# A change to a kernel

A Trainium2 kernel in Tile for eight cores. Each change is traced through the code before it is run; then its result is given, and at the end why.

## The inputs

From the reference program:

~~~python
D_MODEL = 1024
BATCH = 1
SEQ = 1024
DEPTH = 1
DEC_BATCH = 1
DEC_SEQ = 256
PAST_LEN = 128
N_META = 16
ATTN_WIDTH = 512
HYENA_WIDTH = D_MODEL - ATTN_WIDTH
N_HEADS = 4
QK_NOPE = 128
QK_ROPE = 64
V_HEAD = ATTN_WIDTH // N_HEADS
Q_LORA = 256
KV_LORA = 128
ROPE_BASE = 10000.0
Q_BLOCK = 128
HYENA_ORDER = 2
SHORT_CONV = 3
FILTER_EMB = 33
FILTER_BANDS = (FILTER_EMB - 1) // 2
FILTER_HIDDEN = 64
N_FILTERS = HYENA_ORDER * 2 * HYENA_WIDTH
DECAY_TARGET = 1e-2
FAST_DECAY_PCT = 0.3
SLOW_DECAY_PCT = 1.5
D_FF = 4 * D_MODEL
NORM_EPS = 1e-6
IN_COLS = Q_LORA + KV_LORA + QK_ROPE + (HYENA_ORDER + 1) * HYENA_WIDTH
kernel_name = "hymba_mla_hyena_encoder"
~~~

The reference program's inputs, by name, type and shape, before any split over the cores:

~~~text
x_prompt: bfloat16 [1, 1024, 1024]
x_sample: bfloat16 [1, 256, 1024]
meta_tokens: bfloat16 [16, 1024]
pre_mix_g: bfloat16 [1, 1024]
w_in: bfloat16 [1, 1024, 1984]
q_norm_g: bfloat16 [1, 256]
w_uq: bfloat16 [1, 256, 768]
kv_norm_g: bfloat16 [1, 128]
w_ukv: bfloat16 [1, 128, 1024]
conv_w: bfloat16 [1, 3, 1536]
f_w1: bfloat16 [1, 33, 64]
f_b1: bfloat16 [1, 64]
f_freq: bfloat16 [1, 64]
f_w2: bfloat16 [1, 64, 64]
f_b2: bfloat16 [1, 64]
f_w3: bfloat16 [1, 64, 2048]
f_decay: bfloat16 [1, 2048]
hy_bias: bfloat16 [1, 2, 512]
attn_out_g: bfloat16 [1, 512]
hy_out_g: bfloat16 [1, 512]
w_o: bfloat16 [1, 1024, 1024]
post_mix_g: bfloat16 [1, 1024]
pre_mlp_g: bfloat16 [1, 1024]
w_ff1: bfloat16 [1, 1024, 4096]
w_ff2: bfloat16 [1, 4096, 1024]
post_mlp_g: bfloat16 [1, 1024]
~~~

## The kernel

This version passes the check below. Parts that the changes do not touch are left out, as marked.

~~~python
import numpy as np
from concourse import mybir
import concourse.bass as bass
from concourse.replica_groups import get_cc_xor_peer_info
F32, BF, F16 = mybir.dt.float32, mybir.dt.bfloat16, mybir.dt.float16
ACT = mybir.ActivationFunctionType
OP = mybir.AluOpType
AX = mybir.AxisListType
GROUP = [list(range(8))]
EPS = 1e-6
LP, LS = 1040, 272
TP, NTP, TS, NTS = 106, 5, 72, 2
WP, WS = TP * NTP, TS * NTS
HC = WP // 2
CU = WP + 2 + WS + 2
SOFF = WP + 2
SB_ = 1045
SIZES = {
    'wu': (3072, 0, 6),
    'hjs': (1024, 8, 8),
    'hjp': (1024, 8, 8),
    'xo1': (2048, 0, 0),
# ... lines 23 to 100 left out
    'kss': (512, 2, 7),
    'PT': (8192, 2, 7),
    'PTm': (1024, 2, 7),
    'sm': (160, 2, 7),
    'mxm': (16, 2, 7),
    'smeta': (256, 2, 7),
    'Pt0': (4160, 2, 7),
    'Pt1': (2080, 0, -1),
    'cx': (1024, 2, 7),
    'oS': (2560, 0, -1),
    'qas': (256, 2, 7),
    'qrs': (256, 2, 7),
    'Ps': (544, 2, 7),
    'PTs': (768, 2, 7),
    'cxs': (256, 2, 7),
    'sqo': (1280, 0, -1),
    'ro': (640, 2, 7),
    'mx': (2560, 2, 9),
# ... lines 119 to 140 left out
    'hbA': (1024, 9, 9),
    'hbB': (1024, 9, 9),
    'hbS': (512, 9, 9),
    'zgA': (2048, 11, 12),
    'zgB': (2048, 11, 12),
    'zgS': (1024, 11, 12),
    'oA': (1024, 11, 12),
    'oB': (1024, 11, 12),
    'oSm': (512, 11, 12),
    'gA': (8192, 10, 12),
    'gB': (8192, 10, 12),
    'gS': (4096, 10, 12),
    'dgc': (2304, 1, 6),
    'hid': (10240, 10, 11),
}
INSIDE = {'wqr': ('PT', 0), 'wukT': ('PT', 2048), 'qn': ('PT', 3072), 'qt': ('PT', 4352), 'Pt1': ('Pt0', 2080), 'oS': ('Pt0', 0), 'sqo': ('Pt0', 2560)}
def _plan():
    placed, offs = [], {}
    for nm, (n, a, b) in sorted(SIZES.items(), key=lambda kv: (-(kv[1][2] - kv[1][1] >= 6), -kv[1][0])):
        if nm in INSIDE:
            continue
        n = (n + 31) // 32 * 32
        cands = sorted([0] + [o + m for o, m, _, _ in placed])
        for o in cands:
            if all(o + n <= o2 or o2 + m2 <= o or b < a2 or b2 < a for o2, m2, a2, b2 in placed):
                break
        placed.append((o, n, a, b))
        offs[nm] = o
    for nm, (host, o) in INSIDE.items():
        offs[nm] = offs[host] + o
    return offs
def input_shard_spec():
    every = ("core_a", "core_b", "hbm")
    return {"x_prompt": (None, every, None), "x_sample": (None, every, None), "hy_bias": (None, None, every)}
def _dft(L, T, nt, rows):
    W, H = T * nt, L // 2
# ... lines 177 to 188 left out
    for m in (ci, si):
        m[H:] = 0
    out = np.zeros((6, rows, nt, W), np.float16)
    for q, m in enumerate((ce, se, co, so, ci, si)):
        out[q, :T] = m.reshape(nt, T, W).transpose(1, 0, 2)
    return out
def _feats(L, pos):
    t = np.clip(pos, 0, None) / (L - 1.0)
    w = 2.0 * np.pi * pos / L
    f = np.linspace(1e-4, 15, 16)[:, None]
    return np.concatenate([t[None], np.cos(f * w[None]), -np.sin(f * w[None])], 0)
def _tables():
# ... lines 201 to 205 left out
    for L, T, nt, o in ((LP, TP, NTP, 0), (LS, TS, NTS, 5)):
# ... lines 207 to 212 left out
    e64 = np.eye(64)
    fold = np.block([[e64, e64], [e64, -e64]])
    dup = np.block([[e64, e64], [e64, e64]])
    mats = np.concatenate([eye, -eye, fold, dup], 1).astype(np.float16)
    inv = 1.0 / (10000.0 ** (np.arange(0, 64, 2) / 64.0))
    rope = np.zeros((8, 128, 176), np.float32)
    for r in range(8):
        pos = np.concatenate([16 + 128 * r + np.arange(128), 16 + 32 * r + np.arange(32), np.arange(16)])
        ang = pos[None, :] * inv[:, None]
        c, s = np.cos(ang), np.sin(ang)
        rope[r] = np.concatenate([c, c, -s, s], 0)
    q = np.arange(128)
    pats = np.concatenate([(q[:, None] % m == q[None, :] % m) for m in (64, 32)], 1).astype(np.float32)
    return feats, tv, mats, rope, pats
ORDER = (
    "ks k0 hs hp u1 la wt u0 at ta u2 k1 mi u2 la la la hp la la u2 u2 u2 la u0 hp u0 u2 u0 at ta ta ta "
    "ta u1 hs hs hp hp ta at ta ta ta ta ta u0 ks at ta at at ta ta k0 k0 hp hp at hp ta ks ks ks ks hs "
    "ks hs hp hs hp hp hs hs u0 hs hp hp at at at h3 h0 h0 hs hs h0 h0 h0 hs hs h1 wt h2 k1 hs at at hs "
    "hs h1 at at at h1 h1 u1 h2 h2 h2 u1 k1 hp hp h2 hp h1 h3 h3 hp hp h3 h3 u1 hp at hp hp at u1 wt wt "
    "wt hs at hs hs hs at w3 at w3 mi mi mi "
).split()
def _span(a):
    (ps, pn), rest = a.ap[0], a.ap[1:]
    p0, f0 = divmod(a.offset, ps) if ps else (0, a.offset)
    lo = f0 + sum(min(0, st * (n - 1)) for st, n in rest)
    hi = f0 + sum(max(0, st * (n - 1)) for st, n in rest) + 1
    return p0, p0 + pn, lo, hi
class _Model:
    def __init__(self):
        self.clk = {"pe": 0.0, "act": 0.0, "dve": 0.0, "pool": 0.0}
        self.writes, self.reads, self.avail, self.slots = {}, {}, {}, {}
        self.last = 0.0
        self.owner = {}
    def slot(self, kind, n, name):
        self.owner[name] = {}
        q = self.slots.setdefault(kind, [])
        if len(q) >= n:
            self.avail[name] = self.released(q[-n])
        q.append(name)
    def released(self, name):
        return max([r[4] for r in self.reads.get(name, [])] + [w[4] for w in self.writes.get(name, [])] + [0.0])
    def free(self, kind, n):
        q = self.slots.get(kind, [])
        return self.released(q[-n]) if len(q) >= n else 0.0
    def land(self, a, t):
        self.writes.setdefault(a.name, []).append((*_span(a), t, "dma"))
    def psum_owner(self, eng, ins, t):
        for a in ins:
            if a.name in self.owner:
                for who, e in self.owner[a.name].items():
                    if who != eng:
                        t = max(t, e + 0.13)
        return t
    def run(self, eng, outs, ins, cost):
        t = self.clk[eng]
        for group, tables in ((ins, (self.writes,)), (outs, (self.writes, self.reads))):
            for a in group:
                p0, p1, lo, hi = _span(a)
                t = max(t, self.avail.get(a.name, 0.0))
                for table in tables:
                    for q0, q1, l2, h2, e, who in table.get(a.name, ()):
                        if q0 < p1 and p0 < q1 and l2 < hi and lo < h2:
                            t = max(t, e + (0.0 if who == eng == "pe" else 0.12 if who == eng else 0.15))
        if eng != "pe":
# ... lines 277 to 284 left out
        for a in outs:
            sp = _span(a)
            inside = lambda r: sp[0] <= r[0] and r[1] <= sp[1] and sp[2] <= r[2] and r[3] <= sp[3]
            for table in (self.writes, self.reads):
                table[a.name] = [r for r in table.get(a.name, ()) if not inside(r)]
            self.writes[a.name].append((*sp, end, eng))
        if eng != "pe":
            self.last = max(self.last, end)
        return end
class _Engine:
    MODELLED = {"matmul", "activation", "copy", "mul", "tensor_copy", "tensor_tensor", "tensor_scalar", "scalar_tensor_tensor", "tensor_reduce", "reciprocal", "memset"}
    def __init__(self, real, name, model):
        self.real, self.nm, self.model = real, name, model
    def __getattr__(self, op):
# ... lines 299 to 301 left out
        def call(*args, **kw):
            aps = [a for a in args if isinstance(a, bass.AP)]
            outs, ins = aps[:1], aps[1:]
            for k_, a in kw.items():
                if isinstance(a, bass.AP):
                    (outs if k_ in ("out", "accum_out") else ins).append(a)
# ... lines 308 to 315 left out
            elif self.nm == "act":
                cost = (0.05 if op in ("copy", "mul") else 0.16) + 0.00083 * cols + (0.09 if len(outs) > 1 else 0)
            else:
                wide = any(a.dtype == F32 for a in outs + ins if a.ap[1:] and int(np.prod([n for st, n in a.ap[1:]])) > 1)
                cost = (0.06 if cols > 4 else 0.12) + cols * (0.00105 if wide else 0.00053)
                if self.nm == "pool":
                    cost = 0.1 + cols * (0.0014 if op != "tensor_scalar" else 0.0037)
            self.model.run(self.nm, outs, ins, cost)
            return f(*args, **kw)
        return call
def kernel(tc, ins, outs):
    nc = tc.nc
    feats_np, tv_np, mats_np, rope_np, pats_np = _tables()
    d_dp = nc.inline_tensor(_dft(LP, TP, NTP, 112), name="dft_p")
    d_ds = nc.inline_tensor(np.ascontiguousarray(_dft(LS, TS, NTS, 80).transpose(1, 0, 2, 3)), name="dft_s")
    d_feats = nc.inline_tensor(feats_np, name="feats_c")
    d_tv = nc.inline_tensor(tv_np, name="tv_c")
    d_mats = nc.inline_tensor(mats_np, name="mats_c")
    d_rope = nc.inline_tensor(rope_np, name="rope_c")
    d_pats = nc.inline_tensor(pats_np, name="pats_c")
    sync = nc.sync
    model = _Model()
    act, dve, pool, pe = (_Engine(e, n_, model) for e, n_ in ((nc.scalar, "act"), (nc.vector, "dve"), (nc.gpsimd, "pool"), (nc.tensor, "pe")))
    def mm(out, lhsT, rhs, start=True, stop=True, skip=False):
        return pe.matmul(out, lhsT, rhs, start=start, stop=stop, skip_group_check=skip)
    from contextlib import ExitStack
    es = ExitStack()
    with es:
# ... lines 344 to 349 left out
        rl = es.enter_context(tc.sbuf_pool(name="rl", bufs=3))
        ps1 = es.enter_context(tc.psum_pool(name="ps1", bufs=4))
        ps2 = es.enter_context(tc.psum_pool(name="ps2", bufs=2))
        big = es.enter_context(tc.sbuf_pool(name="big", bufs=1))
        offs = _plan()
        made = {}
        def TL(shape, dt, name, first=True):
            if name in made:
                return made[name]
            n = (2 if dt != F32 else 4) * int(np.prod(shape[1:]))
            assert n <= SIZES[name][0], (name, n)
            made[name] = big.tile(shape, dt, name=name, tag=name, offset=offs[name])
            return made[name]
        pending = {}
        def bank():
            q = model.slots.get("b", [])
            if len(q) >= 4 and q[-4] in pending:
                pending[q[-4]]()
            t = ps1.tile([128, 512], F32, name="bk", tag="bk")
            model.slot("b", 4, t[:].name)
            return t
        def dbl():
            t = ps2.tile([128, 2, 512], F32, name="db", tag="db")
            model.slot("d", 2, t[:].name)
            return t
        SYNC_DEP = mybir.DependencyInfo(mybir.DependencyClass.Sync, mybir.DependencyReason.DATA)
        chain = []
        def after(inst, other):
            tc.add_manual_dep(inst.ins, other.ins.name, SYNC_DEP, reason="load order")
        def bulk(out, in_, gate=None):
            i_ = sync.dma_start(out=out, in_=in_)
            if len(chain) >= 3:
                after(i_, chain[-3])
            if gate is not None:
                after(i_, gate)
            chain.append(i_)
            return i_
        mats = cst.tile([128, 512], F16, name="mats")
        I16, NI16, FM, DUP = (mats[:, 128 * i:128 * (i + 1)] for i in range(4))
        ones = cst.tile([128, 512], BF, name="ones")
        dve.memset(ones[:], 1.0)
        epsT = cst.tile([128, 1], F32, name="epsT")
# ... lines 392 to 397 left out
        vecB = TL([11, 128], BF, name="vecB")
        vecC = TL([32, 128], BF, name="vecC")
        tv = TL([128, 21], F32, name="tv")
        ft = TL([33, 2, WP + WS], F16, name="ft")
# ... lines 402 to 408 left out
        vrow = {}
        def rows(q, tile_, base, lst):
            rowi = 0
            for nm, n in lst:
                q.dma_start(out=tile_[rowi:rowi + n, :], in_=ins[nm][0].rearrange("(k p) -> k p", p=128))
                vrow[nm] = base + rowi
                rowi += n
        sync.dma_start(out=xo1[:], in_=ins["x_prompt"][0, :, :])
        act.dma_start(out=mats[:], in_=d_mats[:, :])
        rows(act, vecA, 0, (("pre_mix_g", 8),))
        dve.memset(fw2[:], 0.0)
        sync.dma_start(out=xo2[0:32, :], in_=ins["x_sample"][0, :, :])
        sync.dma_start(out=xo2[32:48, :], in_=ins["meta_tokens"][:, :])
        def load_wc(hf):
            sync.dma_start(out=wc[:, hf:hf + 4, 0:448], in_=ins["w_in"][0, hf * 128:(hf + 4) * 128, 0:448].rearrange("(k p) c -> p k c", p=128))
        load_wc(0)
        pid = sync.partition_id()
        sync.dma_start(out=dcr[:], in_=ins["f_decay"][:, :].rearrange("k (q c) -> k q c", q=4)[:, :, bass.ds(pid * 64, 64)])
        def load_wu(g):
            sync.dma_start(out=wu[:, :, g, :],
                           in_=ins["w_in"][0, :, 448 + 512 * g:448 + 512 * (g + 1)].rearrange("(k p) c -> p k c", p=128)[:, :, bass.ds(pid * 64, 64)])
# ... lines 430 to 434 left out
        vrow["conv"], vrow["hyb"] = 11, 20
        def strips(gate):
            cw = ins["conv_w"][0].rearrange("j (g c) -> j g c", g=3)
            after(sync.dma_start(out=vecB[0:9, 0:64], in_=ins["conv_w"][0].rearrange("j (g c) -> (j g) c", g=3)[:, bass.ds(pid * 64, 64)]), gate)
            for j in range(3):
                sync.dma_start(out=vecB[3 * j:3 * j + 3, 64:128], in_=cw[2 - j, :, bass.ds(pid * 64, 64)])
            sync.dma_start(out=vecB[9:11, :].rearrange("o (r c) -> o r c", r=2), in_=ins["hy_bias"][0].unsqueeze(1).to_broadcast([2, 2, 64]))
            load_wu(0)
            for hf in (0, 64):
                sync.dma_start(out=fw3[hf:hf + 64, :, :],
                               in_=ins["f_w3"][0].rearrange("k (q c) -> k q c", q=4)[:, :, bass.ds(pid * 64, 64)])
            load_wu(1)
            sync.dma_start(out=rope[:], in_=d_rope[bass.ds(pid, 1), :, :].rearrange("a p c -> (a p) c"))
        def pool_loads():
            for i, nm in enumerate(("f_b1", "f_freq", "f_b2")):
                pool.dma_start(out=vecF[i:i + 1, :].rearrange("p (r c) -> p r c", r=2), in_=ins[nm][:, :].unsqueeze(1).to_broadcast([1, 2, 64]))
            pool.dma_start(out=ft[:], in_=d_feats[:, :, :])
        vrow["q_norm_g"], vrow["kv_norm_g"] = 8, 10
        vt = cst.tile([128, 64], F32, name="vt")
        vtF = cst.tile([128, 4], F32, name="vtF")
        def flip(dst, src, n):
            b_ = bank()
            mm(b_[:, 0:n], src[:, :], I16[0:n, 0:n])
            dve.tensor_copy(dst, b_[:, 0:n])
        def V(nm, i=0, n=1):
            return vt[:, vrow[nm] + i:vrow[nm] + i + n]
        def warm(n):
            b_ = bank()
            for _ in range(n):
                mm(b_[:, :], ones[:, 0:128], ones[:, :])
        def colnorm(dst, sq_parts, n, dim):
            b_ = bank()
            for i, sp in enumerate(sq_parts):
                mm(b_[:, 0:n], ones[:, 0:128], sp, start=i == 0, stop=i == len(sq_parts) - 1)
            ms = rot_ln.tile([128, 176], F32, name="lg")
            act.activation(ms[:, 0:n], b_[:, 0:n], ACT.Ln, scale=1.0 / dim, bias=epsT[:, 0:1])
            act.activation(dst, ms[:, 0:n], ACT.Exp, scale=-0.5)
        def rstd(dst, src, P, dim):
            ms = rot.tile([128, 1], F32, name="ms")
            act.activation(ms[0:P, :], src, ACT.Ln, scale=1.0 / dim, bias=epsT[0:P, 0:1])
            act.activation(dst, ms[0:P, :], ACT.Exp, scale=-0.5)
        def adv(gen, n=1):
            for _ in range(n):
                if next(gen, gen) is gen:
                    return False
            return True
        streams, names = [], {}
        flags = {}
        def busy(eng, d):
            pass
        kinds = {}
        def named(nm, gen):
            names[id(gen)] = nm
            return gen
        def uses(kind, gen):
            kinds[id(gen)] = kind
            return gen
        def run_streams():
            for o in ORDER:
                if o[0] == "w" and o[1:].isdigit():
                    warm(int(o[1:]))
                    continue
                g_ = next(g_ for g_ in streams if names[id(g_)] == o)
                next(g_, None)
            for g_ in list(streams):
                assert next(g_, None) is None, names[id(g_)]
        TABLES = "natural_log_exp_and_others"
        act.preload_act_table_set(TABLES)
        scr = cst.tile([128, 8, 8], BF, name="scr")
# ... lines 504 to 512 left out
        CF = WP + WS
        MAGIC = 12582912.0
        fpar = cst.tile([128, 3], F32, name="fpar")
# ... lines 516 to 524 left out
        def xnorm(xt, P):
            junk = rot.tile([128, 1024], BF, name="junk")
            ss = rot.tile([128, 1], F32, name="ss")
            act.activation(junk[0:P, :], xt[0:P, :], ACT.Square, accum_out=ss[0:P, :])
            rs = rot.tile([128, 1], F32, name="rs")
            rstd(rs[0:P, :], ss[0:P, :], P, 1024)
            return rs
        def xscale(xt, P, c0, rs):
            dg = rot.tile([128, 128], F16, name="dg")
            dve.tensor_scalar(dg[0:P, 0:P], I16[0:P, 0:P], rs[0:P, :], None, OP.mult)
            for kk in range(2):
                b = bank()
                for k in range(4):
                    mm(b[:, k * P:(k + 1) * P], xt[0:P, (kk * 4 + k) * 128:(kk * 4 + k + 1) * 128], dg[0:P, 0:P])
                i_ = dve.tensor_tensor(aown[:, kk * 4:kk * 4 + 4, c0:c0 + P], b[:, 0:4 * P].rearrange("p (k t) -> p k t", k=4),
                                       V("pre_mix_g", kk * 4, 4).unsqueeze(2).to_broadcast([128, 4, P]), OP.mult)
            return i_
# ... lines 542 to 552 left out
        def decay(dst, T, o, i):
            for ab in range(2):
                bias = tv[0:T, 14 + o + i:15 + o + i] if ab else 0.0
                act.activation(dst[:, i, ab, :], adc[0:T, :], ACT.Exp, scale=tv[0:T, 7 * ab + o + i:7 * ab + o + i + 1], bias=bias)
# ... lines 557 to 567 left out
        def wrap_in(pieces, bias):
            for pt, lo, n in pieces:
                act.activation(fy[:, lo:lo + n], pt, ACT.Identity, scale=fpar[:, 0:1], bias=bias)
        def wrap():
            dve.tensor_scalar(fr[:], fy[:], MAGIC, MAGIC, OP.add, OP.subtract)
            dve.tensor_tensor(fy[:], fy[:], fr[:], OP.subtract)
# ... lines 574 to 606 left out
        act.preload_act_table_set(TABLES)
        model.clk["act"] += 1.28
        sq1 = TL([128, 2, 160], BF, name="sq1")
        act.activation(sq1[:].rearrange("p m t -> p (m t)"), cq[:, 0:320], ACT.Square)
        cc.wait_inc(cc.sems[0], n1, acquire=[aTp])
        cc.wait_inc(cc.sems[1], n2, acquire=[aTs])
        model.land(aTp, 13.0)
        model.land(aTs, 14.6)
        rq = TL([128, 160], F32, name="rq")
        rk = TL([128, 176], F32, name="rk")
# ... lines 617 to 620 left out
        pats = cst.tile([128, 256], F32, name="pats")
        def latents():
            yield "at", 14.0
            flip(vt[:, 8:11], vecK, 3)
            flip(vt[:, 11:22], vecB, 11)
            colnorm(rk[:], [sq2[:]], 176, 128)
            for q in (2, 5, 8):
                dve.tensor_scalar(dgc[:, q, :], I16, V("conv", q), None, OP.mult)
            flags["dgc2"] = model.last + 0.13
            yield 0.1, ()
            dve.tensor_tensor(kvo[:, 1, :], ck[:, 176:352], rope[:], OP.mult)
            k_done = dve.scalar_tensor_tensor(kvo[:, 0, :], ck[:, 0:176], V("kv_norm_g"), rk[:], OP.mult, OP.mult)
            n3 = cc.remote_dma_broadcast_einops(kva[:], kvo[:, :, 0:160], remote_sem=cc.sems[2], repeat="R p a t -> S p R a t")
            loads(k_done)
            model.last = 0.0
            for i in (1, 2):
                decay(dcP, TP, 0, i)
                flags["decP%d" % i] = model.last + 0.13
            yield 0.1, ()
            colnorm(rq[:], [sq1[:, 0, :], sq1[:, 1, :]], 160, 256)
            for m in range(2):
                dve.scalar_tensor_tensor(cqn[:, m, :], cq[:, m * 160:(m + 1) * 160], V("q_norm_g", m), rq[:], OP.mult, OP.mult)
            for q in (0, 3, 6, 1, 4, 7):
                pool.tensor_scalar(dgc[:, q, :], I16, V("conv", q), None, OP.mult)
            for o_ in range(2):
                pool.tensor_scalar(dgb[:, o_, :], I16, V("hyb", o_), None, OP.mult)
            flags["dgc0"] = flags["dgc1"] = model.clk["pool"] + 0.13
            flags["cqn"] = model.clk["dve"] + 0.13
            model.last = 0.0
            for i in (3, 4):
                decay(dcP, TP, 0, i)
                flags["decP%d" % i] = model.last + 0.13
            yield 0.0, ()
            rows(pool, vecC, 22, (("attn_out_g", 4), ("hy_out_g", 4), ("post_mix_g", 8), ("pre_mlp_g", 8), ("post_mlp_g", 8)))
            pool.dma_start(out=pats[:], in_=d_pats[:, :])
            for i in range(2):
                decay(dcS, TS, 5, i)
            yield 0.0, (), "decS"
            yield "at", 19.0
            cc.wait_inc(cc.sems[2], n3, acquire=[kva[:]])
            model.land(kva[:], 19.0)
            ec.close()
            e2x.append(es.enter_context(ExitStack()))
            e2x.append(e2x[0].enter_context(cs))
            yield 0.0, (), "E1"
        e2x = []
        dp = TL([112, 6, NTP, WP], F16, name="dp")
        dsm = TL([80, 6, NTS, WS], F16, name="dsm")
        wq = TL([128, 2, 768], BF, name="wq")
        wkv = TL([128, 1024], BF, name="wkv")
        wo = TL([128, 8, 1024], BF, name="wo")
        for q in (0, 2):
            bulk(dp[:, q], d_dp[q])
        def loads(gate):
            bulk(wq[:], ins["w_uq"][0].rearrange("(k p) c -> p k c", p=128), gate=gate)
            bulk(wkv[:], ins["w_ukv"][0])
            for q in (1, 3):
                bulk(dp[:, q], d_dp[q])
            t_ = 18.5
            for tl_, d_ in ((dp[:, 0], 1.8), (dp[:, 2], 1.8), (wq[:], 3.0), (wkv[:], 0.8), (dp[:, 1], 1.8), (dp[:, 3], 1.8), (dsm[:], 0.9), (dp[:, 4], 1.8), (dp[:, 5], 1.8)):
                t_ += d_
                model.land(tl_, t_)
            bulk(dsm[:], d_ds[:, :, :, :])
            for q in (4, 5):
                bulk(dp[:, q], d_dp[q])
            for k in range(0, 8, 2):
                bulk(wo[:, k:k + 2, :], ins["w_o"][0, k * 128:(k + 2) * 128, :].rearrange("(k p) c -> p k c", p=128))
        w1 = [None] * 8
        def load_w1(k, gate=None):
            w1[k] = TL([128, 8, 512], BF, name="w1_%d" % k)
            for hf in (0, 4):
                bulk(w1[k][:, hf:hf + 4, :], ins["w_ff1"][0, hf * 128:(hf + 4) * 128, 512 * k:512 * (k + 1)].rearrange("(k p) c -> p k c", p=128), gate=gate)
        xA, xB = TL([128, 512], BF, name="xA"), TL([128, 512], BF, name="xB")
        xS = TL([128, 256], BF, name="xS")
        gmP, glP = TL([128, 512], BF, name="gmP"), TL([128, 512], BF, name="glP")
        gmS, glS = TL([128, 256], BF, name="gmS"), TL([128, 256], BF, name="glS")
        def late_rows():
            for j in range(2):
                for tl, nm in ((gmP, "post_mix_g"), (glP, "post_mlp_g")):
                    sync.dma_start(out=tl[64 * j:64 * (j + 1), :], in_=ins[nm][:, 512 * j:512 * (j + 1)].to_broadcast([64, 512]))
                for tl, r0 in ((xA, 0), (xB, 64)):
                    sync.dma_start(out=tl[64 * j:64 * (j + 1), :], in_=ins["x_prompt"][0, r0:r0 + 64, 512 * j:512 * (j + 1)])
            for j in range(4):
                for tl, nm in ((gmS, "post_mix_g"), (glS, "post_mlp_g")):
                    sync.dma_start(out=tl[32 * j:32 * (j + 1), :], in_=ins[nm][:, 256 * j:256 * (j + 1)].to_broadcast([32, 256]))
                sync.dma_start(out=xS[32 * j:32 * (j + 1), :], in_=ins["x_sample"][0, :, 256 * j:256 * (j + 1)])
        KP = TL([128, 2, 2, WP], F32, name="KP")
        KS = TL([128, 2, 2, WS], F32, name="KS")
        cbs = {}
        def taps(nm, dcs, T, nt, off, do, L, key):
            tap = TL([T, 2, nt, 256], F16, name=nm)
            for i in range(nt):
                if nt == 2 and i == 0:
                    yield "need", "decS"
                if nt > 2 and i > 0:
                    yield "need", "decP%d" % i
                pair = bank(), bank()
# ... lines 718 to 720 left out
                for ab in range(2):
                    dve.tensor_tensor(tap[:, ab, i, :], pair[ab][0:T, 0:256], dcs[:, i, ab], OP.mult)
                model.last = 0.0
                yield 0.2, ()
            eng = dve if nt > 2 else pool
            tq = tap[:].rearrange("p ab i (o d c) -> p ab i o d c", o=2, d=2)
            for o_ in range(2):
# ... lines 728 to 730 left out
            for ab in range(2):
                f_, g_ = tq[:, ab, :, :, 0, :], tq[:, ab, :, :, 1, :]
                eng.tensor_tensor(sd[:, 0, ab], f_, g_, OP.add)
                eng.tensor_tensor(sd[:, 1, ab], f_, g_, OP.subtract)
            fl = lambda a: a.rearrange("p i o c -> p (i o c)")
            for ty in range(2):
                eng.tensor_tensor(fl(cb[:, 2 * ty]), fl(sd[:, ty, 0]), fl(sd[:, ty, 1]), OP.add if ty == 0 else OP.subtract)
                eng.tensor_tensor(fl(cb[:, 2 * ty + 1]), fl(sd[:, ty, 0]), fl(sd[:, ty, 1]), OP.subtract if ty == 0 else OP.add)
            cbs[L] = cb
            yield 0.0, (("dve", 3.0),) if nt > 2 else (("pool", 4.0),), key
        def get(nch):
            return dbl()[:] if nch == 2 else bank()[:].unsqueeze(1)
        def spectra(o_, T, nt, W, D, K, L):
            yield "need", "cb%d" % L
            cb = cbs[L]
            nch = 2 if W > 512 else 1
            cw_ = W // nch
            for ri in range(2):
                t = get(nch)
                for c in range(nch):
# ... lines 751 to 759 left out
        def queries():
# ... lines 761 to 794 left out
            for c in range(2):
                b = bank()
                mm(b[:, 0:320], DUP, qt[:, 2 * c:2 * c + 2, :])
                act.copy(qr[:, 2 * c:2 * c + 2, :].rearrange("p h t -> p (h t)"), b[:, 0:320])
            yield 0.4, (("act", 1.0),), "q"
        U = TL([128, 3, CU], F16, name="U")
        Z = TL([128, 3, CU], F16, name="Z")
        pool.memset(Z[:, :, 0:1], 0.0)
        pool.memset(Z[:, :, CU - 1:CU], 0.0)
        def uproj(g):
            t = dbl()
# ... lines 806 to 826 left out
            dve.tensor_copy(Z[:, g, 1:1 + WP].rearrange("p (c w) -> p c w", c=2), t[:, :, 0:265])
            pool.memset(Z[64:128, g, 1:2], 0.0)
            yield 0.85, (("dve", 0.7),), "zp%d" % g
            b = bank()
            for j in range(3):
                mm(b[:, 0:WS], dgc[:, 3 * j + g, :], U[:, g, SOFF + j:SOFF + j + WS], start=j == 0, stop=j == 2)
            dve.tensor_copy(Z[:, g, SOFF + 1:SOFF + 1 + WS], b[:, 0:WS])
            pool.memset(Z[64:128, g, SOFF + 1:SOFF + 2], 0.0)
            yield 0.25, (("dve", 0.3),), "zs%d" % g
        def hyena(T, nt, W, D, K, base, sfx):
            zin = Z[:, 2, base:base + W]
            nch = 2 if W > 512 else 1
            cw_ = W // nch
            cv_ = lambda a: a.rearrange("p (c w) -> p c w", c=nch)
            yield "need", "z%s2" % sfx
            for o_ in range(2):
                gate = Z[:, o_, base:base + W]
                zf = TL([T, nt, 128], BF, name="zf" + sfx)
                t = get(nch)
                for i in range(nt):
                    mm(t[0:T, i // 4, (i % 4) * 128:(i % 4 + 1) * 128], zin[:, T * i:T * (i + 1)], FM)
                flat = lambda a: a[0:T].rearrange("p b w -> p (b w)")[:, 0:nt * 128].rearrange("p (i c) -> p i c", c=128)
                act.copy(zf[:], flat(t))
                yield 0.35 if nch == 2 else 0.15, (("act", 0.7 if nch == 2 else 0.3),)
                yield "need", "K%s%d" % (sfx, o_)
                pr = TL([128, 4, W], BF, name="pr" + sfx)
                if nch == 1:
                    both = bank()
                for ri in range(2):
                    t = get(nch) if nch == 2 else both[:, 256 * ri:256 * ri + 256].unsqueeze(1)
                    for c in range(nch):
                        for i in range(nt):
                            mm(t[0:64, c, 0:cw_], zf[:, i, 64 * ri:64 * ri + 64], D[0:T, ri, i, c * cw_:(c + 1) * cw_], start=i == 0, stop=i == nt - 1)
                            mm(t[64:128, c, 0:cw_], zf[:, i, 64 - 64 * ri:128 - 64 * ri], D[0:T, 2 + ri, i, c * cw_:(c + 1) * cw_], start=i == 0, stop=i == nt - 1)
                    for q, (xi, ki) in enumerate(((0, 0), (0, 1), (1, 1), (1, 0))):
                        if xi == ri:
                            dve.tensor_tensor(cv_(pr[:, q, :]), t[:, 0:nch, 0:cw_], cv_(K[:, o_, ki, :]), OP.mult)
                    busy("dve", 0.7 if nch == 2 else 0.3)
                    yield 1.4 if nch == 2 else 0.16, (("dve", 0.7 if nch == 2 else 0.3),) if ri else ()
                YT = TL([T, 2, nt, 128], BF, name="YT" + sfx)
                for ri in range(2):
                    t = get(nch)
                    for i in range(nt):
                        ov = t[0:T, i // 4, (i % 4) * 128:(i % 4 + 1) * 128]
                        mm(ov, pr[:, (0, 1)[ri], T * i:T * (i + 1)], I16, start=True, stop=False)
                        mm(ov, pr[:, (2, 3)[ri], T * i:T * (i + 1)], NI16 if ri == 0 else I16, start=False, stop=True)
                    (dve.tensor_copy if ri else act.copy)(YT[:, ri], flat(t))
                yield 1.4 if nch == 2 else 0.5, (("act", 1.2 if nch == 2 else 0.6),)
                t = get(nch)
                for c in range(nch):
                    sl = slice(c * cw_, (c + 1) * cw_)
                    for i in range(nt):
                        st, sp = i == 0, i == nt - 1
                        mm(t[0:64, c, 0:cw_], YT[:, 0, i, 0:64], D[0:T, 0, i, sl], start=st, stop=False)
                        mm(t[64:128, c, 0:cw_], YT[:, 0, i, 64:128], D[0:T, 4, i, sl], start=st, stop=False)
                    for i in range(nt):
                        st, sp = i == 0, i == nt - 1
                        mm(t[0:64, c, 0:cw_], YT[:, 1, i, 64:128], D[0:T, 5, i, sl], start=False, stop=sp)
                        mm(t[64:128, c, 0:cw_], YT[:, 1, i, 0:64], D[0:T, 1, i, sl], start=False, stop=sp)
                PQ = TL([128, W], BF, name="PQ" + sfx)
                act.copy(cv_(PQ[:]), t[:, 0:nch, 0:cw_])
                yield 2.8 if nch == 2 else 0.35, (("act", 0.7 if nch == 2 else 0.35),)
                yield "need", "z%s%d" % (sfx, o_)
                t = get(nch)
                for c in range(nch):
                    sl = slice(c * cw_, (c + 1) * cw_)
                    mm(t[:, c, 0:cw_], dgb[:, o_, :], zin[:, sl], start=True, stop=False)
                    mm(t[:, c, 0:cw_], FM, PQ[:, sl], start=False, stop=True)
                zo = TL([128, W], BF, name="zo%d" % o_ + sfx)
                if o_ == 0:
                    dve.tensor_tensor(cv_(zo[:]), t[:, 0:nch, 0:cw_], cv_(gate), OP.mult)
                else:
                    dve.tensor_tensor(cv_(zo[0:64, :]), t[0:64, 0:nch, 0:cw_], cv_(gate[0:64]), OP.mult)
                    dve.tensor_tensor(cv_(zo[64:128, :])[:, ::-1, ::-1], t[64:128, 0:nch, 0:cw_], cv_(gate[64:128]), OP.mult)
                zin = zo[:]
                yield 0.65 if nch == 2 else 0.2, (("dve", 0.8 if nch == 2 else 0.4),)
            P, L = (128, LP) if nch == 2 else (32, LS)
# ... lines 904 to 913 left out
        SCL = 192.0 ** -0.5
        mx = TL([128, 8, 160], F16, name="mx")
        mixb = {}
        def attention():
# ... lines 918 to 920 left out
            kss = TL([128, 256], F16, name="kss")
            pool.tensor_copy(kss[:].rearrange("p (r t) -> p r t", r=8), kva[:, :, 0, 128:160])
            bm = bank()
            for h in range(4):
# ... lines 925 to 931 left out
            PT = TL([128, 8, 4, 128], F16, name="PT")
            PTm = TL([16, 4, 128], F16, name="PTm")
            def keys(j0):
                b = bank()
                for j in range(j0, min(10, j0 + 4)):
                    src = kva[:, j, 0, 0:128] if j < 8 else kss[:, (j - 8) * 128:(j - 7) * 128]
                    mm(b[:, (j - j0) * 128:(j - j0 + 1) * 128], src, I16)
                n = min(10, j0 + 4) - j0
                if j0 == 8:
                    mm(b[0:16, 256:384], kvo[:, 0, 160:176], I16)
                (act.copy if j0 != 4 else dve.tensor_copy)(kvK[:, j0:j0 + n, :].rearrange("p j c -> p (j c)"), b[:, 0:n * 128])
                if j0 == 8:
                    act.copy(kvM[:], b[0:16, 256:384])
            Pts, sc_, dgs = {}, {}, {}
            def scores(h):
                sc_[h] = []
                for c in range(2):
                    b = bank()
                    mm(b[:], qa[:, h, 0:128], kva[:, 4 * c:4 * c + 4, 0, 0:128], start=True, stop=False)
                    mm(b[:], qr[:, h, 0:128], kva[:, 4 * c:4 * c + 4, 1, 0:128], start=False, stop=True)
                    dve.tensor_reduce(sm[:, h, c:c + 1], b[:], AX.X, OP.max)
                    sc_[h].append(b)
                    pending[b[:].name] = lambda: exps(h)
                dve.tensor_scalar(sm[:, h, 0:1], sm[:, h, 0:1], sm[:, h, 1:2], mxm[:, h:h + 1], OP.max, OP.max)
                dve.tensor_scalar(sm[:, h, 1:2], sm[:, h, 0:1], -SCL, None, OP.mult)
            def exps(h):
                if h in Pts:
                    return
                for b in sc_[h]:
                    pending.pop(b[:].name)
                Pt = TL([128, 1040], F16, name="Pt%d" % (h % 2))
                for c in range(2):
                    act.activation(Pt[:, 512 * c:512 * (c + 1)], sc_[h][c][:], ACT.Exp, scale=SCL, bias=sm[:, h, 1:2], accum_out=sm[:, h, 2 + c:3 + c])
                act.activation(Pt[:, 1024:1040], smeta[:, h, :], ACT.Exp, scale=SCL, bias=sm[:, h, 1:2], accum_out=sm[:, h, 4:5])
                Pts[h] = Pt
            def norms(h):
                dve.tensor_scalar(sm[:, h, 2:3], sm[:, h, 2:3], sm[:, h, 3:4], sm[:, h, 4:5], OP.add, OP.add)
                dve.reciprocal(sm[:, h, 5:6], sm[:, h, 2:3])
                dgs[h] = rl.tile([128, 128], F16, name="dga")
                dve.tensor_scalar(dgs[h][:], I16, sm[:, h, 5:6], None, OP.mult)
            def trans(h):
                Pt = Pts[h]
                dg = dgs[h]
                for c in range(2):
                    b = bank()
                    for j in range(4):
                        mm(b[:, j * 128:(j + 1) * 128], Pt[:, (4 * c + j) * 128:(4 * c + j + 1) * 128], dg[:])
                    (act.copy if c else dve.tensor_copy)(PT[:, 4 * c:4 * c + 4, h, :], b[:].rearrange("p (j q) -> p j q", j=4))
                b = bank()
                mm(b[0:16, 0:128], Pt[:, 1024:1040], dg[:])
                dve.tensor_copy(PTm[:, h, :], b[0:16, 0:128])
            def head(h):
                yield "need", ("att" if h < 2 else "tr%d" % (h - 2))
                scores(h)
                yield 1.05, ()
                exps(h)
                busy("dve", 1.3)
                yield 1.05, (("act", 1.7),), "sc%d" % h
                norms(h)
                yield 0.0, ()
                trans(h)
                busy("act", 0.6)
                yield 0.65, (("dve", 1.0),), "tr%d" % h
# ... lines 995 to 1025 left out
            dg = rot.tile([128, 128], F16, name="dga")
# ... lines 1027 to 1057 left out
                dve.scalar_tensor_tensor(mx[:, h, :], oS[:, h, :], V("attn_out_g", h), ro[:], OP.mult, OP.mult)
            yield 0.4, (("act", 0.6), ("dve", 1.2)), "mx"
        def mixhalf():
            yield "need", "mx"
            for nm, P, c0, n in GR:
                mixb[nm] = bank()
                for k in range(4):
                    for j in range(128 // P):
                        mm(mixb[nm][P * j:P * (j + 1), 0:n], mx[:, k, c0:c0 + P], wo[:, k, j * n:(j + 1) * n], start=k == 0, stop=False)
                yield 1.0, ()
        GR = (("A", 64, 0, 512), ("B", 64, 64, 512), ("S", 32, 128, 256))
        args_p = (TP, NTP, WP, dp, KP, LP)
        args_s = (TS, NTS, WS, dsm, KS, LS)
        def att_all():
            yield "need", "cqn"
            yield "at", 22.5
            yield from queries()
            yield "need", "E1"
            flip(vt[:, 22:54], vecC, 32)
            yield from attention()
        def weights():
            for key in ("zs0", "zs1", "zs2", "cb%d" % LS):
                yield "need", key
            load_w1(0)
            load_w1(1)
            late_rows()
            for k in (2, 3, 4):
                load_w1(k)
            yield 0.0, ()
        cs = tc.collective(replica_groups=GROUP, shared_outs=[hrcs["p"][:], hrcs["s"][:]], sems=2)
        sends = {}
        def send(sfx):
            e2 = e2x[1]
            sends[sfx] = e2.remote_dma_broadcast_einops(hrcs[sfx][:], hsds[sfx][:], remote_sem=e2.sems[0 if sfx == "p" else 1],
                                                        rearrange="R p S c -> S p R c")
        def hyp():
            yield "need", "cqn"
            yield "at", 21.0
            yield from hyena(TP, NTP, WP, dp, KP, 1, "p")
            send("p")
            yield 0.0, ()
        def hys():
            yield from hyena(TS, NTS, WS, dsm, KS, SOFF + 1, "s")
            yield "need", "hsdp"
            send("s")
            yield 0.0, ()
        def then(*gens):
            for g_ in gens:
                yield from g_
        def guarded(key, gen):
            yield "need", key
            yield from gen
        def at(t, gen):
            yield "at", t
            yield from gen
# ... lines 1113 to 1117 left out
            named("ta", at(15.0, uses("bb", then(taps("tapP", dcP, TP, NTP, 0, 0, LP, "cb%d" % LP), taps("tapS", dcS, TS, NTS, WP, 5, LS, "cb%d" % LS))))),
# ... lines 1119 to 1134 left out
        for P, sfx in ((128, "p"), (32, "s")):
            junk = TL([128, 8, 64], BF, name="hj" + sfx)
            st = rot.tile([128, 2], F32, name="hst")
# ... lines 1138 to 1141 left out
        w2 = [TL([128, 4, 1024], BF, name="w2_%d" % k) for k in range(8)]
# ... lines 1143 to 1145 left out
        def late_rows_norm(P, c0, hrc, st):
            rstd(st[0:P, 1:2], st[0:P, 0:1], P, 512)
            dg = rot.tile([128, 128], F16, name="hdg")
            dve.tensor_scalar(dg[0:P, 0:P], I16[0:P, 0:P], st[0:P, 1:2], None, OP.mult)
            return dg
        def late_cols(P, c0, hrc, dg):
            t = bank()
            for j in range(4):
                mm(t[:, j * P:(j + 1) * P], hrc[:, 2 * j:2 * j + 2, :].rearrange("p r c -> p (r c)"), dg[0:P, 0:P])
            dve.tensor_tensor(mx[:, 4:8, c0:c0 + P], t[:, 0:4 * P].rearrange("p (j t) -> p j t", j=4),
                              V("hy_out_g", 0, 4).unsqueeze(2).to_broadcast([128, 4, P]), OP.mult)
        LATE = ((128, 0, hrcs["p"]), (32, 128, hrcs["s"]))
# ... lines 1158 to 1160 left out
        def pat(nm):
            return pats[:, 128:256] if nm == "S" else pats[:, 0:128]
        def square(src, n):
            jk = rl.tile([128, 512], BF, name="jk")
            s_ = rl.tile([128, 1], F32, name="ssq")
            act.activation(jk[:, 0:n], src, ACT.Square, accum_out=s_[:])
            return s_
        def total(s_, nm):
            t_ = dbl()
            mm(t_[:, 0, 0:1], pat(nm), s_[:])
            return t_[:, 0, 0:1]
        def proj(w, src, ks, P, c0, n, out, k0, k1):
            for k in ks:
                for j in range(128 // P):
                    mm(out[P * j:P * (j + 1), 0:n], src[:, k, c0:c0 + P], w(k)[:, j * n:(j + 1) * n], start=k == k0, stop=k == k1)
        f_in = TL([128, 8, 160], BF, name="f_in")
        hres, yg, ssq, rs_, hbf = {}, {}, {}, {}, {}
        def mix_proj(nm, P, c0, n):
            proj(lambda k: wo[:, k, :], mx, range(4, 8), P, c0, n, mixb[nm], 0, 7)
            ssq[nm] = square(mixb[nm][:, 0:n], n)
            yg[nm] = TL([128, n], F32, name="yg" + nm)
            dve.tensor_tensor(yg[nm][:], mixb[nm][:, 0:n], (gmS if nm == "S" else gmP)[:], OP.mult)
        def mix_norm(nm, P, c0, n):
            tt = total(ssq[nm], nm)
            rs_[nm] = rl.tile([128, 1], F32, name="rs1")
            rstd(rs_[nm][:], tt, 128, 1024)
            hbf[nm] = TL([128, n], BF, name="hb" + nm)
            dve.scalar_tensor_tensor(hbf[nm][:], yg[nm][:], rs_[nm][:, 0:1], xg[nm][:], OP.mult, OP.add)
        def mix_cols(nm, P, c0, n):
            nt = n // 128
            t = dbl()
            b = t[:, 0, :]
            for c in range(nt):
                mm(b[:, c * 128:(c + 1) * 128], hbf[nm][:, c * 128:(c + 1) * 128], I16)
            J = 128 // P
            fv = f_in[:, :, c0:c0 + P].rearrange("p (j c) t -> p c j t", j=J)
            gv = V("pre_mlp_g", 0, 8).rearrange("p (j c) -> p c j", j=J)
            bv = b[:, 0:nt * 128].rearrange("p (c j t) -> p c j t", c=nt, j=J)
            for c in range(nt):
                dve.tensor_tensor(fv[:, c], bv[:, c], gv[:, c].unsqueeze(2).to_broadcast([128, J, P]), OP.mult)
# ... lines 1201 to 1216 left out
        def stats(nm, n):
# ... lines 1218 to 1223 left out
            l_ = cst.tile([128, 3], F32, name="lq" + nm)
# ... lines 1225 to 1231 left out
        for step, lo in enumerate(range(0, 32, 3)):
# ... lines 1233 to 1237 left out
            r_ = rl.tile([128, 480], BF, name="r_")
# ... lines 1239 to 1247 left out
        def ff2(nm, P, c0, n):
            ys[nm] = bank()
            proj(w2v, hid, range(16), P, c0, n, ys[nm], 0, 31)
            yield
            proj(w2v, hid, range(16, 32), P, c0, n, ys[nm], 0, 31)
            ssq[nm] = square(ys[nm][:, 0:n], n)
            zgs[nm] = TL([128, n], F32, name="zg" + nm)
            dve.scalar_tensor_tensor(zgs[nm][:], ys[nm][:, 0:n], qv[nm], (glS if nm == "S" else glP)[:], OP.mult, OP.mult)
            yield
        def emit(cc, gi, nm, P, c0, n):
            tt = total(ssq[nm], nm)
            ms = rl.tile([128, 1], F32, name="ms3")
            act.activation(ms[:], tt, ACT.Ln, scale=aq[nm], bias=epsT[:, 0:1])
            rs = rl.tile([128, 1], F32, name="rs3")
# ... lines 1262 to 1272 left out
        def store(nm, P, c0, n):
            for j in range(128 // P):
                if nm == "S":
                    dst = outs[1][0].rearrange("(r t) (j c) -> j t r c", r=8, j=4)[j]
                else:
                    dst = outs[0][0].rearrange("(r ab t) (j c) -> ab j t r c", r=8, ab=2, j=2)[0 if nm == "A" else 1, j]
                (act if j % 2 and nm == "S" else sync).dma_start(out=dst, in_=gat[nm][P * j:P * (j + 1), :, :])
# ... lines 1280 to 1292 left out
~~~

## The check

Each version is built for the chip and then run in the instruction-level simulator with its race detector on. The run must end, and the outputs must be finite and agree with the reference within bounds. A version can fail by a data race, a semaphore race, a deadlock, NaN or inf, wrong values, a read of memory that it has not written, or a refusal by the build. The simulator fills memory that was never written with NaN and refuses most reads of bytes that still belong to an earlier tile. Tile gives a tile its slot at its first write; tiles of one tag take their slots in the order in which the code first writes them, while other ready work may be reordered; a deadlock over slots is found when the kernel is built.

## Change 1, to the kernel above

~~~diff
--- before.py
+++ after.py
@@ -153,7 +153,7 @@
     'dgc': (2304, 1, 6),
     'hid': (10240, 10, 11),
 }
-INSIDE = {'wqr': ('PT', 0), 'wukT': ('PT', 2048), 'qn': ('PT', 3072), 'qt': ('PT', 4352), 'Pt1': ('Pt0', 2080), 'oS': ('Pt0', 0), 'sqo': ('Pt0', 2560)}
+INSIDE = {'wqr': ('PT', 0), 'wukT': ('PT', 2048), 'qn': ('PT', 3072), 'qt': ('PT', 4352), 'Pt1': ('Pt0', 2080), 'oS': ('wq', 0), 'sqo': ('Pt0', 2560)}
 def _plan():
     placed, offs = [], {}
     for nm, (n, a, b) in sorted(SIZES.items(), key=lambda kv: (-(kv[1][2] - kv[1][1] >= 6), -kv[1][0])):
@@ -225,11 +225,11 @@
     pats = np.concatenate([(q[:, None] % m == q[None, :] % m) for m in (64, 32)], 1).astype(np.float32)
     return feats, tv, mats, rope, pats
 ORDER = (
-    "ks k0 hs hp u1 la wt u0 at ta u2 k1 mi u2 la la la hp la la u2 u2 u2 la u0 hp u0 u2 u0 at ta ta ta "
-    "ta u1 hs hs hp hp ta at ta ta ta ta ta u0 ks at ta at at ta ta k0 k0 hp hp at hp ta ks ks ks ks hs "
-    "ks hs hp hs hp hp hs hs u0 hs hp hp at at at h3 h0 h0 hs hs h0 h0 h0 hs hs h1 wt h2 k1 hs at at hs "
-    "hs h1 at at at h1 h1 u1 h2 h2 h2 u1 k1 hp hp h2 hp h1 h3 h3 hp hp h3 h3 u1 hp at hp hp at u1 wt wt "
-    "wt hs at hs hs hs at w3 at w3 mi mi mi "
+    "ks u2 wt k0 la at ta mi u1 k1 u0 hs hp u2 ta u0 u2 u2 la la ta u1 u2 u2 ta ta ta ta la ta ta la la "
+    "u1 ta ks ta hp hp at at la hp hs at hs u1 hp ta u1 k0 k0 at ta hp at at hp ta ta u0 k1 u0 u0 u0 u1 "
+    "hp at at at h3 h1 h0 h0 ks k1 ks ks ks h0 hp h0 ks hs h0 hs hp h2 hp at h1 hp hp hs wt wt wt wt hp "
+    "h1 h1 hs hs hs at hp hs hs at h1 h3 hp hs h3 hs at h3 at hp hs h3 hs hp hp at at hp hs hp hs at hs "
+    "at hs hs h2 at h2 w4 mi mi mi h2 h2 "
 ).split()
 def _span(a):
     (ps, pn), rest = a.ap[0], a.ap[1:]
@@ -362,9 +362,6 @@
             return made[name]
         pending = {}
         def bank():
-            q = model.slots.get("b", [])
-            if len(q) >= 4 and q[-4] in pending:
-                pending[q[-4]]()
             t = ps1.tile([128, 512], F32, name="bk", tag="bk")
             model.slot("b", 4, t[:].name)
             return t
@@ -651,8 +648,6 @@
                 decay(dcP, TP, 0, i)
                 flags["decP%d" % i] = model.last + 0.13
             yield 0.0, ()
-            rows(pool, vecC, 22, (("attn_out_g", 4), ("hy_out_g", 4), ("post_mix_g", 8), ("pre_mlp_g", 8), ("post_mlp_g", 8)))
-            pool.dma_start(out=pats[:], in_=d_pats[:, :])
             for i in range(2):
                 decay(dcS, TS, 5, i)
             yield 0.0, (), "decS"
@@ -685,6 +680,8 @@
                 bulk(dp[:, q], d_dp[q])
             for k in range(0, 8, 2):
                 bulk(wo[:, k:k + 2, :], ins["w_o"][0, k * 128:(k + 2) * 128, :].rearrange("(k p) c -> p k c", p=128))
+            rows(sync, vecC, 22, (("attn_out_g", 4), ("hy_out_g", 4), ("post_mix_g", 8), ("pre_mlp_g", 8), ("post_mlp_g", 8)))
+            sync.dma_start(out=pats[:], in_=d_pats[:, :])
         w1 = [None] * 8
         def load_w1(k, gate=None):
             w1[k] = TL([128, 8, 512], BF, name="w1_%d" % k)
@@ -853,13 +850,19 @@
                 if nch == 1:
                     both = bank()
                 for ri in range(2):
-                    t = get(nch) if nch == 2 else both[:, 256 * ri:256 * ri + 256].unsqueeze(1)
-                    for c in range(nch):
-                        for i in range(nt):
-                            mm(t[0:64, c, 0:cw_], zf[:, i, 64 * ri:64 * ri + 64], D[0:T, ri, i, c * cw_:(c + 1) * cw_], start=i == 0, stop=i == nt - 1)
-                            mm(t[64:128, c, 0:cw_], zf[:, i, 64 - 64 * ri:128 - 64 * ri], D[0:T, 2 + ri, i, c * cw_:(c + 1) * cw_], start=i == 0, stop=i == nt - 1)
+                    part = lambda r: both[:, 256 * r:256 * r + 256].unsqueeze(1)
+                    if nch == 2:
+                        ts_ = {ri: get(nch)}
+                    else:
+                        ts_ = {0: part(0), 1: part(1)} if ri == 0 else {}
+                    for r, t in ts_.items():
+                        for c in range(nch):
+                            for i in range(nt):
+                                mm(t[0:64, c, 0:cw_], zf[:, i, 64 * r:64 * r + 64], D[0:T, r, i, c * cw_:(c + 1) * cw_], start=i == 0, stop=i == nt - 1)
+                                mm(t[64:128, c, 0:cw_], zf[:, i, 64 - 64 * r:128 - 64 * r], D[0:T, 2 + r, i, c * cw_:(c + 1) * cw_], start=i == 0, stop=i == nt - 1)
                     for q, (xi, ki) in enumerate(((0, 0), (0, 1), (1, 1), (1, 0))):
                         if xi == ri:
+                            t = ts_[ri] if nch == 2 else part(ri)
                             dve.tensor_tensor(cv_(pr[:, q, :]), t[:, 0:nch, 0:cw_], cv_(K[:, o_, ki, :]), OP.mult)
                     busy("dve", 0.7 if nch == 2 else 0.3)
                     yield 1.4 if nch == 2 else 0.16, (("dve", 0.7 if nch == 2 else 0.3),) if ri else ()
~~~

### Trace

1. The hunks, in order.
- INSIDE: `'oS'` moves from `('Pt0', 0)` to `('wq', 0)`. Only byte offsets change.
- ORDER: a new token list. It decides the order in which the generators `at`, `h0`..`h3`, `ta`, `la`, `mi` and the others are advanced, so it also decides program order.
- `bank()`: the call `pending[q[-4]]()` goes. Tag `bk`, four PSUM slots.
- `latents`: the loads of `vecC` and `pats` leave the pool queue.
- `loads`: the same loads return on the sync queue.
- `hyena`: for `nch == 1` both halves of `both` are multiplied before the first `tensor_tensor`.

2. The oS move. `wq` is `[128, 2, 768]` BF, which is 2*768*2 = 3072 bytes per partition. `oS` is 2560 bytes in SIZES, so it fits at offset 0. Is `wq` read after oS is written? `wq` is the query weight and `queries()` runs inside `att_all` before `yield from attention()`, where oS is used. The body of `queries` and the SIZES entry of `wq` are left out, so whether another tile takes those bytes cannot be settled here. No fault is drawn from it.

3. What a token does. `run_streams` runs `next(g_, None)` once per token. A yielded `"need", key` is discarded there: nothing waits, nothing checks a flag. So a "need" protects nothing at this point, and ORDER alone must put every producer before its consumer.

4. Does the token count still match? For `ta`: one "at", ten yields in the prompt `taps` (first piece 1, four pieces of 2, the end 1), four in the sample `taps`, so 15. The new string has 15. `mi` has one need and three pieces, 4; the new string has 4. `wt` has four needs and one yield, 5; there are 5. `at` occurs 20 times in both the old and the new string. Each of h0..h3 has 5, the five yields of `head`: need, scores, exps, norms, trans. The final `assert next(g_, None) is None` holds on these counts.

5. Order of `la` against `ta`. Token la 3 decays pieces 1 and 2, la 4 pieces 3 and 4, la 5 the sample pieces. In the new string la 3 comes before ta 4 (piece 1). la 4 comes after ta 7 (the need of decP3) and before ta 8 (piece 3). la 5 is before ta 13. ta 11 finishes `cb1040`, and the second and third `k0` come after it. This part is right.

6. The heads. In the old string all five tokens of h0, h1, h2 and h3 were used before the last five `at` tokens, and `mi mi mi` ended the list. In the new string h0 finishes first, h1 finishes before the second `h3`, and h3 finishes on the fifth line. For h2 the first token (the need) is on the fourth line. Its others are at the end: "at hs hs h2 at h2 w4 mi mi mi h2 h2". So scores(2) is token 2, exps(2) is token 3, then `w4`, three `mi`, then norms(2) and trans(2).

7. The question is whether anything before that tail reads what trans(2) writes. `trans(h)` writes `PT[:, 4 * c:4 * c + 4, h, :]` and `PTm[:, h, :]`, and it is the only printed writer of the h=2 part. The 20th and last `at` token stands between the second and third `h2`. The stream `at` is `att_all`, which ends with `yield from attention()`. That generator's last printed lines are `dve.scalar_tensor_tensor(mx[:, h, :], oS[:, h, :], V("attn_out_g", h), ro[:], ...)` and the yield with key `"mx"`.

8. Could token 20 be something other than that yield? The streams must all be exhausted: the list holds 20 `at` tokens before and after, and the closing assert demands that nothing is yielded beyond them. The old version passes with 20, so the "mx" yield is reached at or before the 20th. The four mx rows of the attention heads are therefore emitted by then.

9. Could mx be complete without head 2? `mixhalf` reads `mx[:, k, c0:c0 + P]` for k in 0..3, one k per head, and its three pieces run at the three `mi` tokens, also before `h2 h2`. The prompt context of head 2 needs normalised, transposed probabilities, and these exist only after `trans(2)`; `norms(2)` has not even made `dgs[2]`. The context lines are left out, but there is no other printed source for head 2's probabilities, and the sample tiles `Ps` and `PTs` are separate.

10. Does Tile put this right by reordering? It tracks dependences from the traced order. A read traced before the write becomes a write-after-read edge: trans(2) would wait for the context matmul, the reverse of what is needed. No reordering supplies the value.

11. What lies in those bytes? PT is `[128, 8, 4, 128]` F16, with head 2 of j at byte (4j+2)*256: j=0 at 512, j=2 at 2560, j=4 at 4608. `INSIDE` puts wqr at PT+0, wukT at PT+2048, qn at PT+3072 and qt at PT+4352. So the unwritten slices of PT are bytes last owned by those earlier tiles, or never written. The simulator refuses most reads of bytes that still belong to an earlier tile. The read is on a fixed program order, so it does not depend on a schedule.

12. Removing `pending`. The scores banks of head h must be read by exps(h) before another `bk` bank takes the slot. By its operands, exps(h) depends on its own two banks, `sm`, `smeta` and its Pt tile, and that Pt tile is last read by trans(h-2), traced before scores(h). None of that hangs on a later bank. No cycle is visible among these operands.

13. `vecC` and `pats`. `loads(k_done)` is called at la 3; `flip(vt[:, 22:54], vecC, 32)` is traced in `att_all` after E1. The writer precedes the reader and the row counts 4+4+8+8+8 = 32 fit. Plain copies are legal on the sync queue.

14. `hyena`. `both` columns 0:256 and 256:512 are filled in turn; by the Trainium skill's PSUM page a `first_mm` clears bits of the whole bank in its quadrants, not data. The r=0 groups have stopped before r=1 starts, so no partial sum is lost. At ri=1 `part(1)` rereads the same bank. This closes.

15. Weighing. Hunks four to six close, and the third shows no cycle. The new ORDER traces attention's end and the mix before norms(2) and trans(2), so the head 2 slices of PT and PTm are read before their only writer, on every schedule. The expected failure is a refused read of bytes holding an earlier tile's data. NaN reaching the output is the next possibility.

Verdict before the run: it reads memory that it has not written, or goes out of bounds (chance of passing: 5 in 100).

### Result

The version read memory that it had not written, or went out of bounds.

~~~text
concourse.bass_interp.WorkerFailure: Worker process crashed during simulation: 1 (exit code 1), 2 (exit code 1), 3 (exit code 1), 4 (exit code 1), 5 (exit code 1), 6 (exit code 1), 7 (exit code 1), 8 (exit code 1)
Worker 1 raised RuntimeError: Attempt to read data for sbuf tensor PT_928 (id: 103) accessed memory that's potentially conflicting with
- wqr_626 (line 361, id: 86)
~~~

## Trying a fix

Steps 6, 7 and 11 found this fault: `PT_928` is the `PT` tile, and `wqr_626` sits at `PT`+0, whose bytes include the j=0 slice of head 2 at 512, unwritten before `trans(2)`. The repair must trace the last four `h2` tokens before the 16th `at`, as the passing ORDER did.

~~~diff
--- before.py
+++ after.py
@@ -229,6 +229,6 @@
     "u1 ta ks ta hp hp at at la hp hs at hs u1 hp ta u1 k0 k0 at ta hp at at hp ta ta u0 k1 u0 u0 u0 u1 "
     "hp at at at h3 h1 h0 h0 ks k1 ks ks ks h0 hp h0 ks hs h0 hs hp h2 hp at h1 hp hp hs wt wt wt wt hp "
-    "h1 h1 hs hs hs at hp hs hs at h1 h3 hp hs h3 hs at h3 at hp hs h3 hs hp hp at at hp hs hp hs at hs "
-    "at hs hs h2 at h2 w4 mi mi mi h2 h2 "
+    "h1 h1 hs hs hs at hp hs hs at h1 h3 hp hs h3 hs at h3 at hp hs h3 h2 h2 h2 h2 hs hp hp at at hp hs hp hs at hs "
+    "at hs hs at w4 mi mi mi "
 ).split()
 def _span(a):
~~~

All four heads now write `PT` and `PTm` before the last five `at` tokens, as in the passing version. `h2` keeps five tokens and `at` keeps twenty. `exps(2)` comes after `trans(0)`, so sharing `Pt0` is sound, and its scores banks are consumed at once. The remaining risk is a fault the first one hid: `oS` in the bytes of `wq`. This weighs less than the cure. Chance of passing: 78 in 100.

The patched version passed the check.

The run confirms that moving the last four `h2` tokens clears the refused read; the patched version was not run on a chip. It cures the fault by tracing the producer first, and checks nothing less. It gives up the change's late placing of head 2 and keeps the rest. Whether the 17th `at` would also have been early enough rests on left-out lines. No run tested the other hunks alone.

## Why change 1 failed

The rule comes from the code: `run_streams` discards the `"need"` keys, so ORDER alone fixes program order, and Tile keeps a later write after an earlier read. Before the change, every head's last token stood before the last five `at` tokens, which protected the reads at attention's end. On a chip (not run) the code gives head 2 stale bytes instead of its probabilities, hence wrong outputs: harm, not a checker objection.

The trace in hindsight. The forecast was right, and by the right cause. Steps 6 to 9 decided it, with step 11 giving the bytes. One detail is false: step 6 puts the first `h2` on the fourth line and the end of h3 on the fifth, but in the string they are on the third and the fourth (its numbers fit only if the line `ORDER = (` is counted). The order it draws from them is right, and nothing turns on the line numbers. Step 9 inferred the reader from left-out context lines, and the runs agree with it. Step 11 left open "or never written"; the message settles that for the read it stopped at. The other hunks, of steps 2, 12, 13 and 14 (oS inside wq, the removed `pending` call, the moved `vecC` and `pats` loads, the split `both`), passed in the simulator together, since the patched version keeps all four; none was run alone.

To carry over. When a change reshuffles a token list that drives generators and discards their "need" keys, count each stream's tokens and check that the token in which a producer writes a tile comes before the token in which a consumer reads it, above all where that tile shares bytes with earlier ones.
